# Spreading the gate-row log1p series over generator steps, and the buffering of the RG-LRU block weights

A Trainium2 kernel in Tile, reviewed for correctness before it was run.

## The reference

~~~python
import math
import jax, jax.numpy as jnp
from jax import lax
import numpy as np
D_MODEL = 2048
BATCH = 1
SEQ = 256
DEPTH = 2
DEC_BATCH = 8
DEC_SEQ = 4
PAST_LEN = 2048
PAGE_SIZE = 128
N_EVEN = (DEPTH + 1) // 2
N_ODD = DEPTH // 2
PLE_DIM = 256
D_FF = 4 * D_MODEL
CONV_W = 4
CHUNK = 64
LN_EPS = 1e-5
RMS_EPS = 1e-6
DN_ALPHA = (2 * DEPTH) ** 0.25
DN_BETA = (8 * DEPTH) ** -0.25
A_HEADS = D_MODEL // 256
A_DK = 128
A_DV = 128
A_QK = A_HEADS * A_DK
A_V = A_HEADS * A_DV
LRU_W = D_MODEL // 2
B_BLOCKS = 8
B_BW = LRU_W // B_BLOCKS
LRU_C = 8.0
CONV_CH = 2 * A_QK + A_V + LRU_W
PROJ_E = CONV_CH + A_V + LRU_W + 2 * A_HEADS
MIX_E = A_V + LRU_W
C_HEADS = D_MODEL // 256
C_DK = 128
C_DV = 256
C_QK = C_HEADS * C_DK
C_V = C_HEADS * C_DV
PROJ_O = 2 * C_QK + 2 * C_V + 2 * C_HEADS
kernel_name = "deltanet_rglru_mlstm_hybrid_step"
F32 = jnp.float32
def layer_norm(x, g, b):
    xf = x.astype(F32)
    mu = jnp.mean(xf, -1, keepdims=True)
    var = jnp.mean(jnp.square(xf - mu), -1, keepdims=True)
    return ((xf - mu) * lax.rsqrt(var + LN_EPS) * g.astype(F32) + b.astype(F32)).astype(x.dtype)
def rms_norm(x, w):
    xf = x.astype(F32)
    return xf * lax.rsqrt(jnp.mean(xf * xf, -1, keepdims=True) + RMS_EPS) * w.astype(F32)
def l2_normalize(x):
    xf = x.astype(F32)
    return xf * lax.rsqrt(jnp.sum(xf * xf, -1, keepdims=True) + 1e-6)
def causal_conv(u, buf, w, b):
    T = u.shape[1]
    full = jnp.concatenate([buf.astype(u.dtype), u], axis=1)
    out = sum(full[:, j:j + T] * w[j] for j in range(CONV_W)) + b
    return out, full[:, T:]
def to_chunks(x, L):
    B, T, H = x.shape[:3]
    x = x.reshape((B, T // L, L, H) + x.shape[3:])
    return jnp.moveaxis(x, (1, 3), (0, 2))
def from_chunks(x):
    x = jnp.moveaxis(x, (0, 2), (1, 3))
    B, NC, L, H = x.shape[:4]
    return x.reshape((B, NC * L, H) + x.shape[4:])
def gated_delta_rule(q, k, v, g, beta, s0, L):
    qc, kc, vc = (to_chunks(t.astype(F32), L) for t in (q, k, v))
    gc = jnp.cumsum(to_chunks(g.astype(F32), L), axis=-1)
    bc = to_chunks(beta.astype(F32), L)
    idx = jnp.arange(L)
    tril = idx[:, None] >= idx[None, :]
    decay = jnp.exp(jnp.where(tril, gc[..., :, None] - gc[..., None, :], -jnp.inf))
    kb = kc * bc[..., None]
    m_strict = jnp.where(idx[:, None] > idx[None, :],
                         jnp.einsum('nbhid,nbhjd->nbhij', kb, kc) * decay, 0.0)
    eye = jnp.eye(L, dtype=F32)
    t_inv = lax.linalg.triangular_solve(eye + m_strict, jnp.broadcast_to(eye, m_strict.shape),
                                        left_side=True, lower=True)
    u = jnp.einsum('nbhij,nbhjd->nbhid', t_inv, vc * bc[..., None])
    w = jnp.einsum('nbhij,nbhjd->nbhid', t_inv, kb * jnp.exp(gc)[..., None])
    qk = jnp.einsum('nbhid,nbhjd->nbhij', qc, kc) * decay
    def step(s, xs):
        q_i, k_i, u_i, w_i, qk_i, g_i = xs
        v_new = u_i - jnp.einsum('bhik,bhkv->bhiv', w_i, s)
        o = (jnp.einsum('bhik,bhkv->bhiv', q_i * jnp.exp(g_i)[..., None], s)
             + jnp.einsum('bhij,bhjv->bhiv', qk_i, v_new))
        g_last = g_i[..., -1:]
        s = (s * jnp.exp(g_last)[..., None]
             + jnp.einsum('bhik,bhiv->bhkv', k_i * jnp.exp(g_last - g_i)[..., None], v_new))
        return s, o
    s_fin, o = lax.scan(step, s0.astype(F32), (qc, kc, u, w, qk, gc))
    return from_chunks(o), s_fin
def rg_lru(x, r_pre, i_pre, lam, h0):
    log_a = -LRU_C * jax.nn.sigmoid(r_pre.astype(F32)) * jax.nn.softplus(-lam.astype(F32))
    a = jnp.exp(log_a)
    bx = jnp.sqrt(-jnp.expm1(2.0 * log_a)) * jax.nn.sigmoid(i_pre.astype(F32)) * x.astype(F32)
    bx = bx.at[:, 0].add(a[:, 0] * h0.astype(F32))
    def combine(left, right):
        a1, b1 = left
        a2, b2 = right
        return a1 * a2, a2 * b1 + b2
    _, h = lax.associative_scan(combine, (a, bx), axis=1)
    return h, h[:, -1]
def mlstm_chunked(q, k, v, ig, fg, c0, n0, m0, L):
    qc, kc, vc = (to_chunks(t.astype(F32), L) for t in (q, k, v))
    igc = to_chunks(ig.astype(F32), L)
    bcum = jnp.cumsum(jax.nn.log_sigmoid(to_chunks(fg.astype(F32), L)), axis=-1)
    idx = jnp.arange(L)
    tril = idx[:, None] >= idx[None, :]
    d_intra = jnp.where(tril, bcum[..., :, None] - bcum[..., None, :] + igc[..., None, :], -jnp.inf)
    g_end = bcum[..., -1:] - bcum + igc
    qk = jnp.einsum('nbhtk,nbhsk->nbhts', qc, kc)
    def step(carry, xs):
        c, n, m = carry
        q_i, k_i, v_i, b_i, d_i, ge_i, qk_i = xs
        inter = b_i + m[..., None]
        m_t = jnp.maximum(inter, jnp.max(d_i, -1))
        e = jnp.exp(inter - m_t)
        s = qk_i * jnp.exp(d_i - m_t[..., None])
        num = (e[..., None] * jnp.einsum('bhtk,bhvk->bhtv', q_i, c)
               + jnp.einsum('bhts,bhsv->bhtv', s, v_i))
        den = e * jnp.einsum('bhtk,bhk->bht', q_i, n) + jnp.sum(s, -1)
        h = num / jnp.maximum(jnp.abs(den), jnp.exp(-m_t))[..., None]
        b_last = b_i[..., -1]
        m_new = jnp.maximum(b_last + m, jnp.max(ge_i, -1))
        sc = jnp.exp(b_last + m - m_new)
        w_s = jnp.exp(ge_i - m_new[..., None])
        c = sc[..., None, None] * c + jnp.einsum('bhs,bhsv,bhsk->bhvk', w_s, v_i, k_i)
        n = sc[..., None] * n + jnp.einsum('bhs,bhsk->bhk', w_s, k_i)
        return (c, n, m_new), h
    (c, n, m), h = lax.scan(step, (c0.astype(F32), n0.astype(F32), m0.astype(F32)),
                            (qc, kc, vc, bcum, d_intra, g_end, qk))
    return from_chunks(h), c, n, m
def delta_lru_mixer(x, conv_buf, s_delta, h_lru, w_in, w_conv, b_conv, a_log, dt_bias, norm_w,
                    w_r, b_r, w_i, b_i, lam, w_out, L):
    B, T, _ = x.shape
    proj = x @ w_in
    s1 = CONV_CH
    s2 = s1 + A_V
    s3 = s2 + LRU_W
    s4 = s3 + A_HEADS
    conv_in, z, gate, a_pre, b_pre = jnp.split(proj, [s1, s2, s3, s4], axis=-1)
    conv_out, conv_new = causal_conv(conv_in, conv_buf, w_conv, b_conv)
    q, k, v, xr = jnp.split(conv_out, [A_QK, 2 * A_QK, 2 * A_QK + A_V], axis=-1)
    q = l2_normalize(jax.nn.silu(q).reshape(B, T, A_HEADS, A_DK)) * (A_DK ** -0.5)
    k = l2_normalize(jax.nn.silu(k).reshape(B, T, A_HEADS, A_DK))
    v = jax.nn.silu(v).reshape(B, T, A_HEADS, A_DV)
    g = -jnp.exp(a_log.astype(F32)) * jax.nn.softplus(a_pre.astype(F32) + dt_bias.astype(F32))
    beta = jax.nn.sigmoid(b_pre.astype(F32))
    o, s_new = gated_delta_rule(q, k, v, g, beta, s_delta, L)
    y_a = (rms_norm(o, norm_w) * jax.nn.silu(z.reshape(B, T, A_HEADS, A_DV).astype(F32))).reshape(B, T, A_V)
    xb = xr.reshape(B, T, B_BLOCKS, B_BW)
    r_pre = jnp.einsum('btnc,ncd->btnd', xb, w_r).reshape(B, T, LRU_W) + b_r
    i_pre = jnp.einsum('btnc,ncd->btnd', xb, w_i).reshape(B, T, LRU_W) + b_i
    h, h_last = rg_lru(xr, r_pre, i_pre, lam, h_lru)
    y_b = h * jax.nn.gelu(gate.astype(F32))
    y = jnp.concatenate([y_a, y_b], axis=-1).astype(x.dtype) @ w_out
    return y, conv_new, s_new, h_last
def mlstm_mixer(x, c0, n0, m0, w_in, b_ig, b_fg, norm_w, w_out, L):
    B, T, _ = x.shape
    proj = x @ w_in
    cuts = [C_QK, 2 * C_QK, 2 * C_QK + C_V, 2 * C_QK + 2 * C_V, 2 * C_QK + 2 * C_V + C_HEADS]
    q, k, v, o_pre, ig, fg = jnp.split(proj, cuts, axis=-1)
    q = q.reshape(B, T, C_HEADS, C_DK)
    k = k.reshape(B, T, C_HEADS, C_DK) * (C_DK ** -0.5)
    v = v.reshape(B, T, C_HEADS, C_DV)
    ig = ig.astype(F32) + b_ig.astype(F32)
    fg = fg.astype(F32) + b_fg.astype(F32)
    h, c, n, m = mlstm_chunked(q, k, v, ig, fg, c0, n0, m0, L)
    y = rms_norm(h, norm_w.reshape(C_HEADS, C_DV)) * jax.nn.sigmoid(o_pre.reshape(B, T, C_HEADS, C_DV).astype(F32))
    y = y.reshape(B, T, C_V).astype(x.dtype) @ w_out
    return y, c, n, m
def run_trunk(x, p, conv, delta, lru, mc, mn, mm, W):
    T = x.shape[1]
    L = math.gcd(T, CHUNK)
    conv_o, delta_o, lru_o, mc_o, mn_o, mm_o = [], [], [], [], [], []
    for layer in range(DEPTH):
        j = layer // 2
        if layer % 2 == 0:
            mix, cb, sd, hl = delta_lru_mixer(
                x, conv[j], delta[j], lru[j], W['w_in_e'][j], W['w_conv_e'][j], W['b_conv_e'][j],
                W['a_log_e'][j], W['dt_bias_e'][j], W['delta_norm_e'][j], W['lru_wr_e'][j],
                W['lru_br_e'][j], W['lru_wi_e'][j], W['lru_bi_e'][j], W['lru_lambda_e'][j],
                W['w_out_e'][j], L)
            conv_o.append(cb)
            delta_o.append(sd)
            lru_o.append(hl)
        else:
            mix, c, n, m = mlstm_mixer(
                x, mc[j], mn[j], mm[j], W['w_in_o'][j], W['b_ig_o'][j], W['b_fg_o'][j],
                W['mlstm_norm_o'][j], W['w_out_o'][j], L)
            mc_o.append(c)
            mn_o.append(n)
            mm_o.append(m)
        h = layer_norm(DN_ALPHA * x + mix.astype(x.dtype), W['ln1_g'][layer], W['ln1_b'][layer])
        ff = jnp.square(jax.nn.relu(h @ W['w_up'][layer])) @ W['w_down'][layer]
        h = layer_norm(DN_ALPHA * h + ff, W['ln2_g'][layer], W['ln2_b'][layer])
        gate = jax.nn.sigmoid((h @ W['w_ple_gate'][layer]).astype(F32))
        x = (h.astype(F32) + gate * (p[layer] @ W['w_ple'][layer]).astype(F32)).astype(x.dtype)
    return (x, jnp.stack(conv_o), jnp.stack(delta_o), jnp.stack(lru_o),
            jnp.stack(mc_o), jnp.stack(mn_o), jnp.stack(mm_o))
def setup_inputs(seed: int = 0) -> dict:
    key = jax.random.key(seed)
    ks = iter(jax.random.split(key, 48))
    def nrm(shape, scale):
        return jax.random.normal(next(ks), shape, F32) * scale
    def unif(shape, lo, hi):
        return jax.random.uniform(next(ks), shape, F32, lo, hi)
    d = {}
    d['x_prompt'] = nrm((BATCH, SEQ, D_MODEL), 1.0)
    d['x_sample'] = nrm((DEC_BATCH, DEC_SEQ, D_MODEL), 1.0)
    d['p_prompt'] = nrm((DEPTH, BATCH, SEQ, PLE_DIM), 1.0)
    d['p_sample'] = nrm((DEPTH, DEC_BATCH, DEC_SEQ, PLE_DIM), 1.0)
    d['state_conv'] = nrm((N_EVEN, DEC_BATCH, CONV_W - 1, CONV_CH), 1.0)
    d['state_delta'] = nrm((N_EVEN, DEC_BATCH, A_HEADS, A_DK, A_DV), 0.3)
    d['state_lru'] = nrm((N_EVEN, DEC_BATCH, LRU_W), 0.5)
    d['state_mlstm_c'] = nrm((N_ODD, DEC_BATCH, C_HEADS, C_DV, C_DK), 0.3)
    d['state_mlstm_n'] = nrm((N_ODD, DEC_BATCH, C_HEADS, C_DK), 0.3)
    d['state_mlstm_m'] = unif((N_ODD, DEC_BATCH, C_HEADS), 0.0, 2.0)
    d['w_in_e'] = nrm((N_EVEN, D_MODEL, PROJ_E), D_MODEL ** -0.5)
    d['w_conv_e'] = nrm((N_EVEN, CONV_W, CONV_CH), CONV_W ** -0.5)
    d['b_conv_e'] = nrm((N_EVEN, CONV_CH), 0.01)
    d['a_log_e'] = jnp.log(unif((N_EVEN, A_HEADS), 1.0, 16.0))
    dt = jnp.exp(unif((N_EVEN, A_HEADS), math.log(1e-3), math.log(1e-1)))
    d['dt_bias_e'] = dt + jnp.log(-jnp.expm1(-dt))
    d['delta_norm_e'] = 1.0 + nrm((N_EVEN, A_DV), 0.02)
    d['lru_wr_e'] = nrm((N_EVEN, B_BLOCKS, B_BW, B_BW), B_BW ** -0.5)
    d['lru_br_e'] = nrm((N_EVEN, LRU_W), 0.01)
    d['lru_wi_e'] = nrm((N_EVEN, B_BLOCKS, B_BW, B_BW), B_BW ** -0.5)
    d['lru_bi_e'] = nrm((N_EVEN, LRU_W), 0.01)
    u = unif((N_EVEN, LRU_W), 0.9, 0.999) ** (1.0 / LRU_C)
    d['lru_lambda_e'] = jnp.log(u) - jnp.log1p(-u)
    d['w_out_e'] = nrm((N_EVEN, MIX_E, D_MODEL), MIX_E ** -0.5 * DN_BETA)
    d['w_in_o'] = nrm((N_ODD, D_MODEL, PROJ_O), D_MODEL ** -0.5)
    d['b_ig_o'] = nrm((N_ODD, C_HEADS), 0.1)
    d['b_fg_o'] = jnp.linspace(3.0, 6.0, C_HEADS, dtype=F32)[None, :] + nrm((N_ODD, C_HEADS), 0.1)
    d['mlstm_norm_o'] = 1.0 + nrm((N_ODD, C_V), 0.02)
    d['w_out_o'] = nrm((N_ODD, C_V, D_MODEL), C_V ** -0.5 * DN_BETA)
    d['ln1_g'] = 1.0 + nrm((DEPTH, D_MODEL), 0.02)
    d['ln1_b'] = nrm((DEPTH, D_MODEL), 0.02)
    d['ln2_g'] = 1.0 + nrm((DEPTH, D_MODEL), 0.02)
    d['ln2_b'] = nrm((DEPTH, D_MODEL), 0.02)
    d['w_up'] = nrm((DEPTH, D_MODEL, D_FF), D_MODEL ** -0.5)
    d['w_down'] = nrm((DEPTH, D_FF, D_MODEL), D_FF ** -0.5 * DN_BETA)
    d['w_ple'] = nrm((DEPTH, PLE_DIM, D_MODEL), PLE_DIM ** -0.5 * 0.5)
    d['w_ple_gate'] = nrm((DEPTH, D_MODEL, D_MODEL), D_MODEL ** -0.5)
    return d
def reference(x_prompt, x_sample, p_prompt, p_sample, state_conv, state_delta, state_lru,
              state_mlstm_c, state_mlstm_n, state_mlstm_m, w_in_e, w_conv_e, b_conv_e, a_log_e,
              dt_bias_e, delta_norm_e, lru_wr_e, lru_br_e, lru_wi_e, lru_bi_e, lru_lambda_e, w_out_e,
              w_in_o, b_ig_o, b_fg_o, mlstm_norm_o, w_out_o, ln1_g, ln1_b, ln2_g, ln2_b, w_up, w_down,
              w_ple, w_ple_gate):
    W = dict(w_in_e=w_in_e, w_conv_e=w_conv_e, b_conv_e=b_conv_e, a_log_e=a_log_e,
             dt_bias_e=dt_bias_e, delta_norm_e=delta_norm_e, lru_wr_e=lru_wr_e, lru_br_e=lru_br_e,
             lru_wi_e=lru_wi_e, lru_bi_e=lru_bi_e, lru_lambda_e=lru_lambda_e, w_out_e=w_out_e,
             w_in_o=w_in_o, b_ig_o=b_ig_o, b_fg_o=b_fg_o, mlstm_norm_o=mlstm_norm_o, w_out_o=w_out_o,
             ln1_g=ln1_g, ln1_b=ln1_b, ln2_g=ln2_g, ln2_b=ln2_b, w_up=w_up, w_down=w_down,
             w_ple=w_ple, w_ple_gate=w_ple_gate)
    bp = x_prompt.shape[0]
    z_conv = jnp.zeros((N_EVEN, bp, CONV_W - 1, CONV_CH), x_prompt.dtype)
    z_delta = jnp.zeros((N_EVEN, bp, A_HEADS, A_DK, A_DV), F32)
    z_lru = jnp.zeros((N_EVEN, bp, LRU_W), F32)
    z_c = jnp.zeros((N_ODD, bp, C_HEADS, C_DV, C_DK), F32)
    z_n = jnp.zeros((N_ODD, bp, C_HEADS, C_DK), F32)
    z_m = jnp.zeros((N_ODD, bp, C_HEADS), F32)
    y_prompt, conv_p, delta_p, lru_p, mc_p, mn_p, mm_p = run_trunk(
        x_prompt, p_prompt, z_conv, z_delta, z_lru, z_c, z_n, z_m, W)
    y_sample, conv_s, delta_s, lru_s, mc_s, mn_s, mm_s = run_trunk(
        x_sample, p_sample, state_conv, state_delta, state_lru,
        state_mlstm_c, state_mlstm_n, state_mlstm_m, W)
    return (y_prompt, y_sample, conv_p, delta_p, lru_p, mc_p, mn_p, mm_p,
            conv_s, delta_s, lru_s, mc_s, mn_s, mm_s)
_drawn_inputs = setup_inputs
def setup_inputs(seed=0):
    import zlib
    import numpy as np
    out = dict(_drawn_inputs(seed))
    spreads = {}
    factors = {'delta_norm_e': 8.0, 'lru_br_e': 23.823, 'lru_bi_e': 8.0, 'mlstm_norm_o': 26.267}
    for name, (base, spread) in spreads.items():
        noise = np.random.default_rng([zlib.crc32(name.encode()), seed]).standard_normal(out[name].shape)
        drawn = base * np.exp(spread * noise) if base else spread * noise
        out[name] = __import__('jax').numpy.asarray(drawn.astype(out[name].dtype))
    for name, factor in factors.items():
        out[name] = (out[name] * factor).astype(out[name].dtype)
    return out
~~~

## The kernel before

This version passed the check below.

Parts that the change does not touch are left out, as marked.

~~~python
import math
from contextlib import ExitStack
import numpy as np
import concourse.bass as bass
import concourse.tile as tile
from concourse import mybir
F32 = mybir.dt.float32
F32R = mybir.dt.float32r
I32 = mybir.dt.int32
AF = mybir.ActivationFunctionType
ALU = mybir.AluOpType
PSUM = bass.MemoryType.PSUM
DRAM = bass.MemoryType.DRAM
NP, NS = 256, 32
NT = NP + NS
NW = 312
S0 = NP + 3
ALPHA = 4 ** 0.25
LN_EPS = 1e-5
RMS_EPS = 1e-6
NEG = -1e30
DKS = 128 ** -0.5
LEVELS = 6
C_IDENT = 0
C_MNEG = C_IDENT + 128
C_MSMP = C_MNEG + 128
C_LEV = C_MSMP + 128
# ... lines 28 to 30 left out
C_VONE = C_B8 + 8
C_LAST = C_VONE + 2
# ... lines 33 to 35 left out
C_GATE = C_H64 + 2
C_END = C_GATE + 40
# ... lines 38 to 65 left out
P_WCONV = 0
P_BCONV = P_WCONV + 128
P_BR = P_BCONV + 32
P_BI = P_BR + 8
P_LAM = P_BI + 8
P_H0 = P_LAM + 8
P_DN = P_H0 + 64
P_MN = P_DN + 1
P_LN = P_MN + 16
P_AL = P_LN + 128
P_DT = P_AL + 1
P_IG = P_DT + 1
P_FG = P_IG + 1
P_M0 = P_FG + 1
P_END = P_M0 + 8
# ... lines 81 to 117 left out
def lay_out(a):
# ... lines 119 to 130 left out
    d["smlstm"] = np.ascontiguousarray(np.concatenate([ct, nn], -1))
    d["wri"] = np.ascontiguousarray(
        np.stack([a["lru_wr_e"][0], a["lru_wi_e"][0]], 2))
    d["w_in_e"] = pack_w(a["w_in_e"][0][:, :6144])
# ... lines 135 to 146 left out
OUTS = {
# ... lines 148 to 175 left out
FIRST = (32, 16, 8, 0)
GATES_AT = (5, 1)
LATE = 12
WARM = 9
# ... lines 180 to 184 left out
class Trunk:
    def __init__(self, ctx, tc, t):
        self.ctx, self.tc, self.nc, self.t = ctx, tc, tc.nc, t
        pool = lambda name, bufs, **k: ctx.enter_context(tc.tile_pool(name=name, bufs=bufs, **k))
# ... lines 189 to 203 left out
    def after(self, gens, gen):
        while any(g in self.sides for g in gens):
            yield
        yield from gen
    def finish(self, gens=None):
        for g in list(self.sides if gens is None else gens):
            for _ in g:
                pass
            if g in self.sides:
                self.sides.remove(g)
# ... lines 214 to 227 left out
            for a, b in ((0, 0), (1, 0), (0, 1)):
                self.mm(out, l[a][:, i], r[b][:, j], n == 3 * len(terms), n == 1)
                n -= 1
    def tr(self, out, a):
        n = a.shape[0]
        self.nc.tensor.transpose(out, a, self.ident[:n, :n])
    def pm(self, shape):
        return self.psm.tile(shape, F32, name="m")
    def pair(self, n):
        h, l = (self.xp.tile([128, 16, NT], F32R, name=n + k) for k in "hl")
        return Matrix(h), Matrix(l)
    def row_space(self, *names):
        buf = [self.xp.tile([128, 16, NT], F32, name=n) for n in names]
        at = [0]
        def take(parts=8):
            i = at[0]
            at[0] += 1
            return buf[i // 16][:parts, i % 16]
        return take
    def split(self, hi, lo, src):
        s = self.nc.scalar.copy(hi, src)
        return self.nc.vector.tensor_sub(lo, src, hi.bitcast(F32)), s
    def rsqrt(self, lp, x, name):
        y, e, q = (lp.tile([128, 2], F32, name=f"rsqrt_{name}{n}") for n in "yeq")
        self.ts(y.bitcast(I32), x.bitcast(I32), 1, ALU.logical_shift_right)
        self.ts(y.bitcast(I32), y.bitcast(I32), -1, ALU.mult, 0x5f3759df, ALU.add)
        self.tt(e, x, y, ALU.mult)
        self.tt(e, e, y, ALU.mult)
        self.ts(e, e, -1.0, ALU.add, 0.72371755, ALU.mult)
        self.stt(q, e, -0.82820779, e, ALU.add, ALU.mult)
        self.stt(q, q, 0.71596592, e, ALU.add, ALU.mult)
        self.stt(q, q, -0.69087494, e, ALU.add, ALU.mult)
        self.stt(y, q, 1.0, y, ALU.add, ALU.mult)
        return y
    def newton(self, y, x, w):
        self.stt(w, y, -0.5, y, ALU.mult, ALU.mult)
        self.tt(w, w, x, ALU.mult)
        self.stt(y, w, 1.5, y, ALU.add, ALU.mult)
    def log1p_exp_neg_abs(self, x, tmp):
        e, d, s, w, q = (tmp() for _ in range(5))
        self.act(e, x, AF.Abs)
        self.act(e, e, AF.Exp, scale=-1.0)
        self.ts(d, e, 2.0, ALU.add)
        self.nc.vector.reciprocal(d, d)
        self.tt(s, e, d, ALU.mult)
        self.tt(w, s, s, ALU.mult)
        self.ts(q, w, 1.0 / 17, ALU.mult)
        for n in (15, 13, 11, 9, 7, 5, 3):
            self.stt(q, q, 1.0 / n, w, ALU.add, ALU.mult)
        self.stt(q, q, 1.0, s, ALU.add, ALU.mult)
        return q
    def slabs(self):
        t = self.t
        full = lambda w, m: [t[w][m, kb] for kb in range(t[w].shape[1])]
        def group(ws, gates=None, at=0):
            ws = [full(*w) for w in ws]
            order = [w[0] for w in ws] + [w[1] for w in ws]
            return order if gates is None else order[:at] + [gates] + order[at:]
        for layer in range(2):
            if layer == 0:
                gates, ms = t["w_ab"], []
                for h in range(8):
                    ms += [("w_in_e", m) for m in (32 + h, 16 + h, 8 + h, h)]
                for n in range(8):
                    ms += [("w_in_e", m) for m in (24 + n, 40 + n)]
            else:
                gates, ms = t["w_if"], []
                for h in range(8):
                    ms += [("w_in_o", m) for m in (8 + h, h, 16 + 2 * h, 17 + 2 * h)]
                ms += [("w_in_o", m) for m in range(32, 48)]
            if layer == 0:
                first = [t["w_first"][i] for i in range(8)]
                first.insert(GATES_AT[0], gates)
            else:
                first = group(ms[:4], gates, GATES_AT[1])
            for w in first:
                yield w, False
            for m in ms[4:]:
                for w in full(*m):
                    yield w, False
            seq = group([("w_out_e" if layer == 0 else "w_out_o", m) for m in range(4)])
            for m in range(4, 16):
                seq += full("w_out_e" if layer == 0 else "w_out_o", m)
            seq += [t[f"w_ple{layer}"][i] for i in range(2)]
            for blk in range(4):
                up = [(f"w_up{layer}", blk * 16 + m) for m in range(16)]
                if blk == 0:
                    seq += group(up[:4])
                for m in up[4 if blk == 0 else 0:]:
                    seq += full(*m)
                for m in range(16):
                    seq += full(f"w_down{layer}", m)[2 * blk:2 * blk + 2]
            seq += [t[f"w_ple{layer}"][i] for i in range(2, 4)]
            seq += group([(f"w_gate{layer}", m) for m in range(4)])
            for m in range(4, 16):
                seq += full(f"w_gate{layer}", m)
            for w in seq:
                yield w, True
    def convert(self, src, extra, parts=1, between=None):
# ... lines 327 to 329 left out
        hi = pools[0].tile([128, 8, 128], F32R, name="hi")
# ... lines 331 to 336 left out
        lo = pools[1].tile([128, 8, 128], F32R, name="lo")
        raw = self.rawp.tile([128, 8, 128], F32, name="raw")
# ... lines 339 to 369 left out
    def gemm(self, x, nkb=2):
        acc = self.acc.tile([128, NT], F32, name="acc")
# ... lines 372 to 377 left out
    def gemms(self, x, outer=0, between=None):
        accs = [self.acc.tile([128, NT], F32, name="acc") for _ in range(4)]
# ... lines 380 to 399 left out
    def first(self, x, between):
        accs = [self.acc.tile([128, NT], F32, name="acc") for _ in range(4)]
# ... lines 402 to 427 left out
    def products(self, x, outer=0, between=None):
        yield from self.gemms(x, outer, between)
        while True:
            yield self.gemm(x)
# ... lines 432 to 449 left out
    def load(self):
        nc, t = self.nc, self.t
        self.todo = self.slabs()
        self.mean = self.cst.tile([128, 128], F32, name="mean")
# ... lines 454 to 458 left out
        x = self.xp.tile([128, 16, NT], F32, name="bh")
        self.raw_x = Matrix(x)
        p = self.cst.tile([128, P_END], F32, name="params")
        c = self.cst.tile([128, C_END], F32, name="consts")
# ... lines 463 to 478 left out
        self.tiny = self.cst.tile([128, 2], F32, name="tiny")
# ... lines 480 to 492 left out
    def scratch(self, layer):
        sm = self.sm
        T = lambda n, s, d=F32: sm.tile([128, *s], d, name=n, bufs=1)
# ... lines 496 to 505 left out
    def tmp(self):
        return self.sm.tile([128, NT], F32, name="tmp", bufs=4)
    def stats_add(self, m):
        y = self.Y[:, m]
        if m == 0:
            self.act(self.s2, y, AF.Square)
            self.nc.vector.tensor_copy(self.s1, y)
            return
        sq = self.tmp()
        self.act(sq, y, AF.Square)
        if m < 15:
# ... lines 517 to 519 left out
    def ple(self, half, i):
        ph, pl = self.php
        hi, lo = self.ahead.pop(0)
        for j in range(4):
            acc = (self.psm if i else self.acc).tile([128, NT], F32, name="m" if i else "acc")
# ... lines 525 to 530 left out
    def layer_norm(self, which, out):
# ... lines 532 to 554 left out
        with self.tc.manual_schedule(engines={mybir.EngineType.DVE, mybir.EngineType.Activation}):
# ... lines 556 to 565 left out
            for _ in self.ple(which, 0):
                pass
            for m in range(2):
                d = self.tt(y(m, 1), y(m, 1), bc(a, 1), ALU.mult)
# ... lines 570 to 575 left out
        with self.behind():
            for _ in self.ple(which, 1):
                pass
            for m in range(4, 16, 2):
                tiles(m)
# ... lines 581 to 596 left out
    def mlp(self, x, f):
        accs = self.products(x, 5)
        for blk in range(4):
# ... lines 600 to 604 left out
            for m in range(16):
                acc = next(accs)
                q = self.tmp()
                self.act(q, acc, AF.Relu)
                self.tt(q, q, q, ALU.mult)
# ... lines 610 to 615 left out
    def gate(self, x, out):
        accs = self.products(x, 5)
        for m in range(16):
            acc = next(accs)
            g = self.tmp()
            self.act(g, acc, AF.Tanh, scale=0.5)
            self.stt(g, g, 1.0, self.Z[:, m], ALU.add, ALU.mult)
            self.stt(g, g, 0.5, self.Y[:, m], ALU.mult, ALU.add)
            if out is None:
                self.nc.sync.dma_start(self.t["y"][m], g)
            else:
                self.split(out[0](m), out[1](m), g)
    def conv(self, lp, acc, c):
        nc, p = self.nc, self.p
        w = lambda j: p[:, P_WCONV + 4 * c + j:P_WCONV + 4 * c + j + 1]
        x = self.cin[self.ncin % len(self.cin)]
        self.ncin += 1
        nc.gpsimd.dma_start(x[:, S0:], self.t["sconv"][c])
        nc.scalar.copy(x[:, 3:S0], acc[:, :NP])
        nc.scalar.copy(x[:, S0:].rearrange("p (b t) -> p b t", t=7)[:, :, 3:7],
                       acc[:, NP:].rearrange("p (b t) -> p b t", t=4))
        nc.gpsimd.dma_start(self.t["conv"][c], x[:, NP:])
        out = lp.tile([128, S0 + 56], F32, name="cv")
        o = out[:, :NW]
        self.act(o, x[:, 3:3 + NW], AF.Identity, bias=p[:, P_BCONV + c:P_BCONV + c + 1], scale=w(3))
        for j in range(3):
            self.stt(o, x[:, j:j + NW], w(j), o, ALU.mult, ALU.add)
        return out
    def smp(self, ap):
        return ap[..., S0:].rearrange("p (b t) -> p b t", t=7)[:, :, 0:4]
    def perm(self, ap):
        return ap.rearrange("p (g b) t -> p g b t", g=2)
    def silu2(self, lp, out, x):
        t = lp.tile([128, NW], F32, name="silu", bufs=1)[:, :x.shape[-1]]
        self.act(t, x, AF.Tanh, scale=0.5)
        self.stt(out, t, 1.0, x, ALU.add, ALU.mult)
    def decay_row(self, h):
        if h < 8:
            self.gcb[h] = self.gp.tile([128, NT], F32, name="gcb", bufs=3)
            self.rowlast = self.nc.sync.dma_start(self.gcb[h], self.dgc[h:h + 1].to_broadcast([128, NT]))
    def delta_gates(self, acc, lp, T):
        nc, p, c = self.nc, self.p, self.c
        acc = yield from self.gate_rows(acc, T)
        rg = T(40)
        nc.vector.memset(rg, 0.0)
        x, sp, g, rst = T(), T(), T(), T()
        nc.scalar.dma_start(rst, self.t["rows"][:, 0])
        self.act(x, acc[0:8], AF.Identity, bias=p[0:8, P_DT:P_DT + 1])
        be = rg[32:40]
        self.act(be, acc[32:40], AF.Tanh, scale=0.5)
        self.ts(be, be, 1.0, ALU.add, 0.5, ALU.mult)
        l = self.log1p_exp_neg_abs(x, T)
        self.ts(sp, x, 0.0, ALU.max)
        self.stt(sp, l, 2.0, sp, ALU.mult, ALU.add)
        ea = lp.tile([8, 1], F32, name="ea")
        with self.behind(self.xlast):
            self.act(ea, p[0:8, P_AL:P_AL + 1], AF.Exp)
        self.ts(g, sp, ea, ALU.mult, -1.0, ALU.mult)
        gc = rg[0:8]
        nc.vector.tensor_tensor_scan(out=gc, data0=rst, data1=g, initial=0.0, op0=ALU.mult, op1=ALU.add)
        self.dgc = self.dr.tile([8, NT], F32, name="dgc")
        nc.scalar.dma_start(self.dgc, gc)
        gl = T()[:, :NS].rearrange("h (b t) -> h b t", t=4)
        gs = gc[:, NP:].rearrange("h (b t) -> h b t", t=4)
        nc.vector.tensor_copy(gl, gs[:, :, 3:4].to_broadcast([8, 8, 4]))
        ds = self.dr.tile([3, 8, 8, 4], F32, name="dds")
        for n, r in enumerate((gs, be[:, NP:].rearrange("h (b t) -> h b t", t=4), gl)):
            nc.scalar.dma_start(ds[n].rearrange("b h t -> h b t"), r)
        for _ in range(LATE):
            yield
        for h in range(3):
            self.decay_row(h)
        tp = self.pm([128, 2, 40])
        for ch in range(2):
            self.tr(tp[:, ch], rg[:, ch * 128:(ch + 1) * 128])
        tg = lp.tile([128, 2, 40], F32, name="tg")
        nc.vector.tensor_copy(tg, tp)
        gT, self.bT = tg[:, :, 0:8], tg[:, :, 32:40]
        K = lambda n: lp.tile([128, 2, 8], F32, name=n)
        self.ngT, self.egT, self.negT, self.wT, self.eglB = K("ngT"), K("egT"), K("negT"), K("wT"), K("eglB")
        self.ts(self.ngT, gT, -1.0, ALU.mult)
        self.act(self.egT, gT, AF.Exp)
        self.ts(self.negT, self.egT, -1.0, ALU.mult)
        yield
        pl = self.pm([128, 2, 8])
        self.mm(pl, c[:, C_LAST:C_LAST + 128], gT)
        self.act(self.eglB, pl, AF.Exp)
        self.tt(self.wT, pl, gT, ALU.subtract)
        s = self.act(self.wT, self.wT, AF.Exp)
        self.rs = lp.tile([128, 3, 2], F32, name="rs")
        with self.behind([s]):
            for n in range(3):
                nc.scalar.dma_start(self.rs[:, n], ds[n].rearrange("(g b) h t -> (b h t) g", g=2))
    def invert(self, lp, mt, levels, res):
        nc, c = self.nc, self.c
        bc = lambda m: m[:, None, :].to_broadcast([128, 2, 128])
        const = lambda at, n: c[:, at:at + n]
        X, full = (lp.tile([128, 2, 128], F32, name=n) for n in ("X", "full"))
        def masked(lev):
            cm = lp.tile([128, 2, 128], F32, name="cm")
            self.tt(cm, mt, bc(self.lev[lev]), ALU.mult)
            return cm
        def times(l, r, w, name):
# ... lines 719 to 723 left out
            ps = lp.tile([128, 2, w], F32, name=name)
# ... lines 725 to 731 left out
        def flip(t):
            f = lp.tile([128, 2, 32], F32, name="f32")
# ... lines 734 to 738 left out
        t = lp.tile([128, 2, 32], F32, name="t32")
        u = lp.tile([128, 2, 32], F32, name="f32")
# ... lines 741 to 752 left out
        if levels > 5:
            u = lp.tile([128, 2, 64], F32, name="t64")
# ... lines 755 to 766 left out
            ps = lp.tile([128, 2, 64], F32, name="q64")
# ... lines 768 to 781 left out
    def sumsq(self, lp, out, src):
        junk = lp.tile([128, 256], F32, name="junk", bufs=1)[:, :src.shape[-1]]
        self.act(junk, src, AF.Square, accum_out=out)
    def delta_scales(self, lp, ssk, beta, w):
        K = lambda n: lp.tile([128, 2], F32, name=n)
# ... lines 787 to 794 left out
    def delta_f(self, lp, ssq, mo):
        K = lambda n: lp.tile([128, 2], F32, name=n)
# ... lines 797 to 800 left out
    def delta_head(self, lp, h, kq, v, z, out):
# ... lines 802 to 814 left out
        K = lambda n: lp.tile([128, 2], F32, name=n)
        B = lambda n, **k: lp.tile([128, 2, 128], F32, name=n, **k)
# ... lines 817 to 840 left out
        mq = lp.tile([128, 2, 2, 128], F32, name="mq")
# ... lines 842 to 849 left out
        res = []
        yield from self.invert(lp, mq[:, :, 0], LEVELS, res)
        X = res[0]
        yield
# ... lines 854 to 891 left out
        yt = lp.tile([128, NP], F32, name="yt", bufs=1)
        self.stt(yt, pt.rearrange("p c t -> p (c t)"), self.dnh, z[:, :NP], ALU.mult, ALU.mult)
        self.split(out[0](h)[:, :NP], out[1](h)[:, :NP], yt)
    def windows(self, lp, n, shape):
        win = [lp.tile([128, *shape, 60], F32, name=f"win{i}", bufs=1) for i in range(n)]
# ... lines 897 to 899 left out
    def delta_sample(self, lp, win, out):
        nc, c = self.nc, self.c
        K = lambda n: lp.tile([128, 2], F32, name=n)
        B = lambda n, **k: lp.tile([128, 2, 128], F32, name=n, **k)
# ... lines 904 to 936 left out
        mq = lp.tile([128, 2, 2, 128], F32, name="mq")
# ... lines 938 to 946 left out
        res = []
        yield from self.invert(lp, mq[:, :, 0], 2, res)
        X = res[0]
        kd = self.parts_by_head(lp, "kd", ksc)
# ... lines 951 to 953 left out
        def load(h, g):
            s = lp.tile([128, 4, 128], F32, name="S", bufs=4)
# ... lines 956 to 992 left out
        yt = lp.tile([128, 2, 4, 8, 4], F32, name="yt", bufs=1)
# ... lines 994 to 1002 left out
    def delta_states(self, lp):
        nc, c = self.nc, self.c
        order = [(2 * m + i, g) for m in range(4) for g in range(2) for i in range(2)]
        def load(j):
            h, g = order[j]
            s = lp.tile([128, 4, 128], F32, name="S", bufs=3)
            nc.gpsimd.dma_start(s, self.t["sdelta"][h, :, 4 * g:4 * g + 4])
            return s
        def rows(m):
            out = []
            for src, parts in ((self.kd, ((0, 0, 2), (64, 0, 2))), (self.yd, ((0, 0, 1), (32, 0, 2), (96, 1, 1)))):
                dst = lp.tile([128, 2, 128], F32, name=f"rows{len(out)}", bufs=2)
# ... lines 1015 to 1022 left out
        for m in range(4):
            kg, yg = pairs.pop(0)
            if m < 3:
                pairs.append(rows(m + 1))
            for g in range(2):
                y4 = lp.tile([128, 4, 128], F32R, name="y4", bufs=1)
                self.tt(y4, yg[:, g:g + 1].to_broadcast([128, 4, 128]),
                        c[:, C_B4:C_B4 + 4][:, :, None].to_broadcast([128, 4, 128]), ALU.mult)
                for i in range(2):
                    j = 4 * m + 2 * g + i
                    h, g = order[j]
                    s = states.pop(0)
                    kh = lp.tile([128, 128], F32R, name="kh", bufs=2)
                    self.act(kh, kg[:, g], AF.Copy, scale=c[:, C_H2 + i:C_H2 + i + 1])
                    for _ in range(2):
                        yield
                    pu = self.pm([128, 4, 128])
                    self.mm(pu, kh, y4)
                    for b in range(4):
                        self.stt(s[:, b], s[:, b], self.eglS[:, h, 4 * g + b:4 * g + b + 1], pu[:, b],
                                 ALU.mult, ALU.add)
                    nc.gpsimd.dma_start(self.t["delta_s"][h, :, 4 * g:4 * g + 4], s)
                    for _ in range(3):
                        yield
                    if j < 14:
                        states.append(load(j + 2))
    def parts_by_head(self, lp, name, src):
        dst = self.dr.tile([4, 2, 4, 8, 256], F32, name=name)
        for n in range(2):
            part = lp.tile([128, 2, 128], F32R, name="cm")
            if n == 0:
                self.nc.scalar.copy(part, src)
                hi = part
            else:
                self.nc.vector.tensor_sub(part, src, hi.bitcast(F32))
            for b in range(4):
                self.nc.sync.dma_start(dst[:, n, b],
                                       part[32 * b:32 * b + 32].bitcast(F32).rearrange("p g d -> p (g d)"))
        return dst
    def lru_consts(self, lp):
        p = self.p
        K = lambda n, w: lp.tile([128, w], F32, name=n)
        hb = K("hb", 16)
        self.ts(hb, p[:, P_BR:P_BR + 16], 0.5, ALU.mult)
        self.hbr, self.hbi = hb[:, 0:8], hb[:, 8:16]
        lam = p[:, P_LAM:P_LAM + 8]
        at = [0]
        def tmp():
            at[0] += 1
            return K(f"lm{at[0]}", 8)
        l = self.log1p_exp_neg_abs(lam, tmp)
        self.nsp4 = K("nsp4", 8)
        self.ts(self.nsp4, lam, -1.0, ALU.mult, 0.0, ALU.max)
        self.stt(self.nsp4, l, 2.0, self.nsp4, ALU.mult, ALU.add)
        self.sp4 = K("sp4", 8)
        self.ts(self.sp4, self.nsp4, 4.0, ALU.mult)
        self.ts(self.nsp4, self.nsp4, -4.0, ALU.mult)
        self.hl = lp.tile([128, 8, 9], F32, name="hl")
    def gelu(self, lp, acc):
        sq, g2 = (lp.tile([128, NT], F32, name=n) for n in ("lsq", "lg2"))
        self.act(sq, acc, AF.Square)
        self.stt(sq, sq, 1.0 / 0.044715, acc, ALU.add, ALU.mult)
        self.act(sq, sq, AF.Tanh, scale=0.044715 * math.sqrt(2 / math.pi))
        self.stt(g2, sq, 1.0, acc, ALU.add, ALU.mult)
        return g2
    def lru_block(self, lp, n, xr, gates, out):
        nc, p = self.nc, self.p
        T = lambda nm, w=NW, **k: lp.tile([128, S0 + 56], F32, name=nm, **k)[:, :w]
        w = lp.tile([128, 2, 128], F32, name="wri")
        with self.behind([self.rowlast]):
            nc.sync.dma_start(w, self.t["wri"][n])
        for _ in range(4 if n < 7 else 2):
            yield
        x = xr[:, :NW]
        pr, pi = self.pm([128, NW]), self.pm([128, NW])
        self.mm(pr, w[:, 0], x)
        self.mm(pi, w[:, 1], x)
        full = lambda nm: lp.tile([128, S0 + 56], F32, name=nm)
        af, uf, hf = full("lru_a"), full("lu"), full("lh")
        a, u, hh = af[:, :NW], uf[:, :NW], hf[:, :NW]
        t, z = T("lla"), T("lz")
        k = slice(n, n + 1)
        self.act(t, pr, AF.Tanh, bias=self.hbr[:, k], scale=0.5)
        self.act(u, pi, AF.Tanh, bias=self.hbi[:, k], scale=0.5)
        self.stt(u, u, 1.0, x, ALU.add, ALU.mult)
        self.act(a, t, AF.Exp, bias=self.nsp4[:, k], scale=self.nsp4[:, k])
        self.act(t, t, AF.Tanh, bias=self.sp4[:, k], scale=self.sp4[:, k])
        self.act(z, a, AF.Square)
        self.stt(z, z, 1.0, t, ALU.add, ALU.mult)
        yield
        r, q = T("lr"), t
        self.act(r, z, AF.Ln, bias=self.tiny[:, 0:1])
        self.act(r, r, AF.Exp, scale=-0.5)
        self.newton(r, z, q)
        self.tt(z, z, r, ALU.mult)
        self.stt(u, u, 0.5, z, ALU.mult, ALU.mult)
        first = lambda ap: self.smp(ap)[:, :, 0]
        ah = lp.tile([128, 8], F32, name="lah")
        self.tt(ah, first(af), p[:, P_H0 + 8 * n:P_H0 + 8 * n + 8], ALU.mult)
        self.tt(first(uf), first(uf), ah, ALU.add)
        nc.vector.memset(first(af), 0.0)
        nc.vector.tensor_tensor_scan(out=hh, data0=a, data1=u, initial=0.0, op0=ALU.mult, op1=ALU.add)
        yield
        while n not in gates:
            yield
        g2 = gates[n]
        nc.scalar.copy(self.hl[:, n, 0:1], hh[:, NP - 1:NP])
        nc.scalar.copy(self.hl[:, n, 1:9], self.smp(hf)[:, :, 3])
        self.stt(g2[:, :NP], g2[:, :NP], 0.5, hh[:, :NP], ALU.mult, ALU.mult)
        gs = g2[:, NP:].rearrange("p (b t) -> p b t", t=4)
        self.stt(gs, gs, 0.5, self.smp(hf), ALU.mult, ALU.mult)
        self.split(out[0](8 + n), out[1](8 + n), g2)
    def layer0_mixer(self, x, n_out):
        nc, tc, t = self.nc, self.tc, self.t
        with ExitStack() as ctx:
            lp = ctx.enter_context(tc.tile_pool(name="l0", bufs=1))
            dp = self.gp = ctx.enter_context(tc.tile_pool(name="dh", bufs=2))
            self.gcb = {}
            lr = ctx.enter_context(tc.tile_pool(name="lru", bufs=1))
            self.dnh = lp.tile([128, 1], F32, name="dnh")
            self.ks = lp.tile([128, 3, 2, 4, 8, 4], F32, name="ks")
            self.zs = lp.tile([128, 2, 4, 8, 4], F32, name="zs")
            self.gcs = lp.tile([128, 2, 4, 8, 4], F32, name="gcs")
            self.eglS = self.cst.tile([128, 8, 8], F32, name="eglS")
            self.cin = [lp.tile([128, S0 + 56], F32, name=f"cin{i}") for i in range(2)]
# ... lines 1148 to 1158 left out
            for h in range(8):
                z = dp.tile([128, NT], F32, name="z", bufs=3)
                self.silu2(dp, z, next(accs))
                v = dp.tile([128, S0 + 56], F32, name="v")
                cv = self.conv(dp, next(accs), 16 + h)
                self.silu2(dp, v[:, :NW], cv[:, :NW])
                if h == 1:
                    self.finish(side)
                    out += self.pair(n_out)
                    with self.behind(self.xlast):
                        self.ts(self.dnh, self.p[:, P_DN:P_DN + 1], 0.5, ALU.mult)
                        self.lru_consts(lp)
                if h >= 2:
                    self.finish([heads[h - 2]])
                kq = dp.tile([128, 2, S0 + 56], F32, name="kq")
                for i, mt in ((0, 8 + h), (1, h)):
                    cv = self.conv(dp, next(accs), mt)
                    self.silu2(dp, kq[:, i, :NW], cv[:, :NW])
                heads.append(self.after(side, self.delta_head(dp, h, kq, v, z, out)))
                self.sides.append(heads[-1])
            heads.append(self.after(heads[6:7], self.delta_sample(dp, win, out)))
            self.sides.append(heads[-1])
            gates = {}
            for n in range(8):
                xr = self.conv(dp, next(accs), 24 + n)
                self.sides.append(self.lru_block(lr, n, xr, gates, out))
                gates[n] = self.gelu(lr, next(accs))
            self.finish(heads)
            self.finish()
            nc.sync.dma_start(t["lru"], self.hl)
        return out
    def max_row(self, h):
        if h < 8:
            self.ngb[h] = self.gp.tile([128, NT], F32, name="ngb")
            self.nc.sync.dma_start(self.ngb[h], self.dng[h:h + 1].to_broadcast([128, NT]))
    def mlstm_gates(self, acc, lp, T):
        nc, p, c = self.nc, self.p, self.c
        bt = lambda ap: ap.rearrange("h (b t) -> h b t", t=4)
        b4 = lambda ap: bt(ap[:, NP:])
        acc = yield from self.gate_rows(acc, T)
        rm = T(72)
        nc.vector.memset(rm, 0.0)
        ig, fg, ls, B, d1, g, m, rst, rmx, ng = (T() for _ in range(10))
        nc.scalar.dma_start(rst, self.t["rows"][:, 1])
        nc.scalar.dma_start(rmx, self.t["rows"][:, 2])
        self.act(ig, acc[0:8], AF.Identity, bias=p[0:8, P_IG:P_IG + 1])
        nc.vector.tensor_copy(fg, acc[32:40])
        self.ts(fg, fg, p[0:8, P_FG:P_FG + 1], ALU.add)
        l = self.log1p_exp_neg_abs(fg, T)
        self.ts(ls, fg, 0.0, ALU.min)
        self.stt(ls, l, -2.0, ls, ALU.mult, ALU.add)
        nc.vector.tensor_tensor_scan(out=B, data0=rst, data1=ls, initial=0.0, op0=ALU.mult, op1=ALU.add)
        a = rm[0:8]
        self.tt(a, ig, B, ALU.subtract)
        m0 = p[0:8, P_M0:P_M0 + 8]
        nc.vector.tensor_copy(d1, a)
        self.ts(d1[:, 0:1], d1[:, 0:1], 0.0, ALU.max)
        self.tt(b4(d1)[:, :, 0], b4(d1)[:, :, 0], m0, ALU.max)
        nc.vector.tensor_tensor_scan(out=g, data0=rmx, data1=d1, initial=0.0, op0=ALU.add, op1=ALU.max)
        self.tt(m, B, g, ALU.add)
        nc.vector.tensor_copy(rm[32:40], g)
        nc.vector.tensor_copy(rm[64:72], m)
        mo = lp.tile([8, 9], F32, name="mout")
        nc.vector.tensor_copy(mo[:, 0:1], m[:, NP - 1:NP])
        nc.vector.tensor_copy(mo[:, 1:9], b4(m)[:, :, 3])
        nc.scalar.dma_start(self.t["mm"], mo)
        self.ts(ng, g, -1.0, ALU.mult)
        self.dng = self.dr.tile([8, NT], F32, name="dng")
        nc.scalar.dma_start(self.dng, ng)
        mg, nm, wr = (bt(T()[:, :NS]) for _ in range(3))
        sc = T()[:, :8]
        self.tt(mg, m0[:, :, None].to_broadcast([8, 8, 4]), b4(g), ALU.subtract)
        self.ts(nm, b4(m), -1.0, ALU.mult)
        self.tt(wr, b4(a), b4(g)[:, :, 3:4].to_broadcast([8, 8, 4]), ALU.subtract)
        self.tt(sc, m0, b4(g)[:, :, 3], ALU.subtract)
        ds = self.dr.tile([3, 8, 8, 4], F32, name="mds")
        for n, r in enumerate((b4(a), mg, nm)):
            nc.scalar.dma_start(ds[n].rearrange("b h t -> h b t"), r)
        dw = self.dr.tile([8, 8, 4], F32, name="dw")
        nc.scalar.dma_start(dw, wr)
        dsc = self.dr.tile([8, 8], F32, name="dsc")
        nc.scalar.dma_start(dsc, sc)
        for _ in range(LATE):
            yield
        tp = self.pm([128, 2, 72])
        for ch in range(2):
            self.tr(tp[:, ch], rm[:, ch * 128:(ch + 1) * 128])
        tg = lp.tile([128, 2, 72], F32, name="mtg")
        nc.vector.tensor_copy(tg, tp)
        self.aT = tg[:, :, 0:8]
        self.emT = lp.tile([128, 2, 8], F32, name="emT")
        self.act(self.emT, tg[:, :, 64:72], AF.Exp, scale=-1.0)
        yield
        pl = self.pm([128, 8])
        self.mm(pl, c[:, C_LAST:C_LAST + 128], tg[:, 1, 32:40])
        self.wT = lp.tile([128, 2, 8], F32, name="mwT")
        gl = lp.tile([128, 8], F32, name="mgl")
# ... lines 1256 to 1260 left out
        self.rs = lp.tile([128, 3, 2], F32, name="mrs")
        self.w4 = lp.tile([128, 8], F32, name="w4")
        self.scB = lp.tile([128, 8, 8], F32, name="scB")
# ... lines 1264 to 1274 left out
    def mlstm_f(self, lp, ss, den, em):
        K = lambda n: lp.tile([128, 2], F32, name=n)
# ... lines 1277 to 1283 left out
    def mlstm_head(self, lp, h, kq, v, win):
# ... lines 1285 to 1296 left out
        k4 = lp.tile([128, 4, 32], F32, name="k4", bufs=1)
        v4 = lp.tile([128, 2, 4, 32], F32, name="v4", bufs=1)
# ... lines 1299 to 1307 left out
        vt = [lp.tile([128, 2, 258], F32R, name=n, bufs=1) for n in ("vh", "vl")]
# ... lines 1309 to 1311 left out
        ksc = lp.tile([128, 256], F32, name="junk", bufs=1).rearrange("p (c d) -> p c d", c=2)
        kp = [lp.tile([128, 2, 128], F32R, name=n, bufs=1) for n in ("kph", "kpl")]
# ... lines 1314 to 1316 left out
        D = lp.tile([128, 3, 128], F32, name="D", bufs=1)
# ... lines 1318 to 1327 left out
        sp = [lp.tile([128, 3, 128], F32R, name=n, bufs=1) for n in ("sTh", "sTl")]
# ... lines 1329 to 1333 left out
        kw, k2 = (lp.tile([128, 128], F32, name=n, bufs=1) for n in ("kw", "k2"))
        kh = lp.tile([128, 128], F32R, name="khr", bufs=1)
        self.act(kw, pt[:, 0], AF.Copy, scale=self.w4[:, h:h + 1])
        v2 = lp.tile([128, 258], F32R, name="v2")
# ... lines 1338 to 1347 left out
        K = lambda n: lp.tile([128, 2], F32, name=n)
# ... lines 1349 to 1352 left out
        hn = lp.tile([128, 2, 257], F32, name="hn", bufs=1)
# ... lines 1354 to 1363 left out
        so = lp.tile([128, 257], F32, name="cs", bufs=1)
# ... lines 1365 to 1374 left out
        for g in range(2):
            yield
            cn = lp.tile([128, 4, 257], F32, name="cn", bufs=3)
# ... lines 1378 to 1387 left out
            k8 = lp.tile([128, 4, 128], F32R, name="k8", bufs=1)
# ... lines 1389 to 1398 left out
    def mlstm_sample(self, lp):
        nc, c = self.nc, self.c
        rs = self.rs
        K = lambda n: lp.tile([128, 2], F32, name=n)
# ... lines 1403 to 1408 left out
        hn = lp.tile([128, 2, 257], F32, name="hn", bufs=1)
        vt = lp.tile([128, 4, 257], F32, name="cn", bufs=3)[:, 0:2]
        nc.gpsimd.memset(vt[:, :, 256:257], 1.0)
        D = lp.tile([128, 3, 128], F32, name="D", bufs=1)
# ... lines 1413 to 1442 left out
    def layer1_mixer(self, x, n_out):
        nc, tc, t = self.nc, self.tc, self.t
        with ExitStack() as ctx:
            lp = ctx.enter_context(tc.tile_pool(name="l1", bufs=1))
            dp = self.gp = ctx.enter_context(tc.tile_pool(name="mh", bufs=2))
            self.ngb = {}
            self.mnh = lp.tile([128, 16], F32, name="mnh")
            self.ts(self.mnh, self.p[:, P_MN:P_MN + 16], 0.5, ALU.mult)
            Z = self.Zm = lp.tile([128, 16, NT], F32, name="mZ")
            self.ksr = lp.tile([128, 2, 2, 4, 8, 4], F32, name="ksr")
            self.vsr = lp.tile([128, 2, 2, 4, 8, 4], F32, name="vsr")
            self.ngs = lp.tile([128, 2, 4, 8, 4], F32, name="ngs")
            self.seen = lp.tile([128, 2, 257], F32, name="seen")
            ts = lp.tile([128, 10, NS], F32, name="ts")
# ... lines 1457 to 1463 left out
            for h in range(8):
                if h >= 2:
                    self.finish([heads[h - 2]])
                kq = dp.tile([128, 2, NT], F32, name="mkq")
                v = dp.tile([128, 2, NT], F32, name="mv")
# ... lines 1469 to 1478 left out
            for m in range(16):
                acc = next(accs)
                self.finish(heads[:m // 2 + 1] if m < late else None)
                g = dp.tile([128, NT], F32, name="og")
# ... lines 1483 to 1492 left out
    def run(self):
        self.load()
        x, names = self.A, "ab"
        for layer in range(2):
# ... lines 1497 to 1500 left out
            with self.tc.tile_pool(name=f"sm{layer}", bufs=2) as self.sm, \
                    self.tc.tile_pool(name=f"ex{layer}", bufs=1 + layer) as self.ex, ExitStack() as late:
                self.scratch(layer)
                if layer == 0:
                    self.late = self.delta_states(late.enter_context(self.tc.tile_pool(name="up", bufs=1)))
# ... lines 1506 to 1516 left out
def kernel(**inputs):
    import concourse.bacc as bacc
    from concourse.bass_utils import run_bass_kernel_spmd
    arrays = lay_out({k: np.asarray(v) for k, v in inputs.items()})
    nc = bacc.Bacc("TRN2", target_bir_lowering=False, num_devices=1)
    aps = {}
    for name, a in arrays.items():
        aps[name] = nc.dram_tensor(f"in_{name}", a.shape, mybir.dt.from_np(a.dtype), kind="ExternalInput").ap()
    for name, shape in OUTS.items():
        aps[name] = nc.dram_tensor(f"out_{name}", shape, F32, kind="ExternalOutput").ap()
# ... lines 1527 to 1530 left out
~~~

## The change

The polynomial that gives log1p(exp(-|x|)) for the softplus gates becomes a generator, so the layer-0 gate rows no longer put one long run of small DVE operations between the evacuations of the first projections. `delta_gates` passes the pauses on to the trunk's stepping. The two callers that have no need of them run the generator to its end, and the result is handed over in `self.log1p`. The RG-LRU gate weights `wri` get two slots, so the load for block n+1 can start while block n is still using its own.

~~~diff
--- before.py
+++ after.py
@@ -271,12 +271,15 @@
         self.nc.vector.reciprocal(d, d)
         self.tt(s, e, d, ALU.mult)
         self.tt(w, s, s, ALU.mult)
         self.ts(q, w, 1.0 / 17, ALU.mult)
+        yield
         for n in (15, 13, 11, 9, 7, 5, 3):
             self.stt(q, q, 1.0 / n, w, ALU.add, ALU.mult)
+            if n % 4 == 3:
+                yield
         self.stt(q, q, 1.0, s, ALU.add, ALU.mult)
-        return q
+        self.log1p = q
     def slabs(self):
         t = self.t
         full = lambda w, m: [t[w][m, kb] for kb in range(t[w].shape[1])]
         def group(ws, gates=None, at=0):
@@ -663,9 +666,10 @@
         self.act(x, acc[0:8], AF.Identity, bias=p[0:8, P_DT:P_DT + 1])
         be = rg[32:40]
         self.act(be, acc[32:40], AF.Tanh, scale=0.5)
         self.ts(be, be, 1.0, ALU.add, 0.5, ALU.mult)
-        l = self.log1p_exp_neg_abs(x, T)
+        yield from self.log1p_exp_neg_abs(x, T)
+        l = self.log1p
         self.ts(sp, x, 0.0, ALU.max)
         self.stt(sp, l, 2.0, sp, ALU.mult, ALU.add)
         ea = lp.tile([8, 1], F32, name="ea")
         with self.behind(self.xlast):
@@ -1069,9 +1073,11 @@
         at = [0]
         def tmp():
             at[0] += 1
             return K(f"lm{at[0]}", 8)
-        l = self.log1p_exp_neg_abs(lam, tmp)
+        for _ in self.log1p_exp_neg_abs(lam, tmp):
+            pass
+        l = self.log1p
         self.nsp4 = K("nsp4", 8)
         self.ts(self.nsp4, lam, -1.0, ALU.mult, 0.0, ALU.max)
         self.stt(self.nsp4, l, 2.0, self.nsp4, ALU.mult, ALU.add)
         self.sp4 = K("sp4", 8)
@@ -1087,9 +1093,9 @@
         return g2
     def lru_block(self, lp, n, xr, gates, out):
         nc, p = self.nc, self.p
         T = lambda nm, w=NW, **k: lp.tile([128, S0 + 56], F32, name=nm, **k)[:, :w]
-        w = lp.tile([128, 2, 128], F32, name="wri")
+        w = lp.tile([128, 2, 128], F32, name="wri", bufs=2)
         with self.behind([self.rowlast]):
             nc.sync.dma_start(w, self.t["wri"][n])
         for _ in range(4 if n < 7 else 2):
             yield
@@ -1203,9 +1209,11 @@
         nc.scalar.dma_start(rmx, self.t["rows"][:, 2])
         self.act(ig, acc[0:8], AF.Identity, bias=p[0:8, P_IG:P_IG + 1])
         nc.vector.tensor_copy(fg, acc[32:40])
         self.ts(fg, fg, p[0:8, P_FG:P_FG + 1], ALU.add)
-        l = self.log1p_exp_neg_abs(fg, T)
+        for _ in self.log1p_exp_neg_abs(fg, T):
+            pass
+        l = self.log1p
         self.ts(ls, fg, 0.0, ALU.min)
         self.stt(ls, l, -2.0, ls, ALU.mult, ALU.add)
         nc.vector.tensor_tensor_scan(out=B, data0=rst, data1=ls, initial=0.0, op0=ALU.mult, op1=ALU.add)
         a = rm[0:8]
~~~

## The check

The check is the build for the chip, then a run in the instruction-level simulator with its race detector on. The run must end, and the outputs must be finite and agree with the reference within bounds. The ways it can end:

A. it passes
B. a data race: two accesses to the same memory (SBUF, PSUM or DRAM) that nothing orders, a PSUM bank conflict among them
C. a semaphore race: a wait that different increments can meet, or an increment or clear that is not ordered with a wait and can change what the wait sees
D. deadlock or hang: instructions wait on each other for ever, whether the build finds the cycle, the simulator stops, or the run times out
E. NaN or inf turns up in an output or on the way
F. wrong values: finite, but they differ from the reference by more than the check allows
G. a read of memory that was never written or still holds another tile's data, or an access out of bounds
H. the build refuses the kernel: no space, an operand or instruction that the hardware rules do not allow, or a check of the builder such as low-precision accumulation
I. the chip stops the program with an error

## The review, before the run

**Generator conversion.** A caller left as `l = self.log1p_exp_neg_abs(...)` would receive a generator object and fail at trace time. The three visible callers are all changed. `delta_gates` is already a generator and uses `yield from`. `lru_consts` and `mlstm_gates` drain it with `for _ in ...: pass`, so they emit the same instructions in the same order as before. `mlstm_gates` adds no yields, so layer 1 keeps its step count.

**The shared attribute `self.log1p`.** It could be overwritten between its assignment and its read. There is no yield between `self.log1p = q` and the end of the generator, and `l = self.log1p` follows at once in each caller. `lru_consts` runs at `h == 1` after `self.finish(side)`, when `delta_gates` has ended. Layer 1 is later still. Safe.

**Count of new pauses.** There is one after `1/17`. The test `n % 4 == 3` holds for 15, 11, 7 and 3, giving four more. `delta_gates` therefore yields five more times, on top of `LATE = 12`. Every consumer of its results is gated. Each head is wrapped in `self.after(side, ...)`, which waits until the side leaves `self.sides`, and `h == 1` drains the side with `self.finish(side)`. If the steps do not suffice, the remainder is emitted in one run at that drain, in program order. This costs time and leaves the results alone.

**PSUM held across the pauses.** `acc[0:8]` and `acc[32:40]` are both read before `yield from`. Nothing after it touches `acc`, so no accumulator is held longer. The `pm` tiles `tp` and `pl` are still first written after the `LATE` loop.

**Row scratch.** `e, d, s, w, q` come from `T()`, which hands out a fresh row each time, and the number of calls is unchanged. The rows live in `xp` buffers whose names may return in `out += self.pair(n_out)`. That call stands after `self.finish(side)`, so all row accesses are traced before the new owner's first write. Tile orders the reuse.

**Row order and DRAM.** `dgc` is written by `nc.scalar.dma_start(self.dgc, gc)` and read by `decay_row` afterwards. `ds` is likewise written before `self.rs` reads it. Tile tracks both dependencies. The edge `self.behind(self.xlast)` on `ea` still points to earlier work, so the later emission makes no cycle.

**`wri` with two slots.** The tile is written by one SP DMA and read by `mm(pr, ...)` and `mm(pi, ...)` of the same block. With two slots, block n+2 waits for block n's matmuls instead of n+1 waiting for n's. This only relaxes a wait. The `rowlast` edge is unchanged, and the last decay rows do not depend on any `wri` load. No new slot cycle appears.

**SBUF space.** This is the place that deserves the least trust. `[128, 2, 128]` fp32 is 1 KiB per partition, so the second slot adds 1 KiB to the layer-0 `lru` pool while `l0` and `dh` are open. Each `[128, 16, NT]` buffer is 18 KiB. The Trainium skill's SBUF page gives about 208 KiB usable per partition. `bufs=1 + layer` for `ex` suggests that layer 0 is the tighter layer. The pool sizes needed for a full sum are in code not shown, so 1 KiB cannot be proved to fit. It is small beside the weight slabs of 4 KiB and the extra-slab pool, and nothing visible shows layer 0 within 1 KiB of the limit.

**Numerics and initialisation.** The series runs the same terms in the same order. `q` is written by `1.0 / 17` before the loop reads it. Dtypes, shapes and masks are untouched.

Chances: A 0.84, B 0.02, C 0.01, D 0.03, E 0.005, F 0.015, G 0.01, H 0.065, I 0.005.

Forecast: A.

## The result

The version passed the check.

## An earlier try

An earlier version of this change read memory that it had not written, or went out of bounds:

~~~text
RuntimeError: Attempt to read data for sbuf tensor bh_92 (id: 9) accessed memory that's uninitialized
~~~

From that version to this one:

~~~diff
--- before.py
+++ after.py
@@ -168,19 +168,19 @@
         np.ascontiguousarray(r["mm"][:, 0]).reshape(1, 1, 8),
         np.ascontiguousarray(cs.transpose(2, 3, 0, 1)).reshape(1, 8, 3, 4096),
         np.ascontiguousarray(r["delta_s"].transpose(2, 0, 1, 3)).reshape(1, 8, 8, 128, 128),
         np.ascontiguousarray(r["lru"][:, :, 1:].transpose(2, 1, 0)).reshape(1, 8, 1024),
         np.ascontiguousarray(ct[..., :256].transpose(2, 0, 3, 1)).reshape(1, 8, 8, 256, 128),
         np.ascontiguousarray(ct[..., 256].transpose(2, 0, 1)).reshape(1, 8, 8, 128),
         np.ascontiguousarray(r["mm"][:, 1:].T).reshape(1, 8, 8),
     )
 FIRST = (32, 16, 8, 0)
-GATES_AT = (4, 1)
+GATES_AT = (5, 1)
 LATE = 12
 WARM = 9
 class Matrix:
     def __init__(self, tile):
         self.tile = tile
     def __call__(self, k):
         return self.tile[:, k]
 class Trunk:
     def __init__(self, ctx, tc, t):
~~~

## Which parts matter

Each of these was run through the same check:

- the change without its part at lines 1091 to 1091 (from `w = lp.tile([128, 2, 128], F32, name="wri")`) of the kernel before: passed the check

## Why

**Evidence.** The version passed. It also passed without the second `wri` slot, so that slot is not needed for a correct result. An earlier try differed only in `GATES_AT`, with `(4, 1)` in place of `(5, 1)`, and failed on an uninitialised read of `bh_92`. The pauses therefore work with the gate slab at index 5.

**Gate slab position.** `first.insert(GATES_AT[0], gates)` puts the gate slab among eight `w_first` slabs. At 4 it stands before `w_first[4]`; at 5 it stands after it. The change leaves `(5, 1)` alone. The name `bh` is given to the raw input tile in `load`, and `pair` and `row_space` build tiles from names passed in. Which of these is `bh_92`, and why one place earlier reads unwritten bytes, rests on left-out lines such as those of `load` and `first`. The runs show that the position matters, not the mechanism.

**Pauses.** There is one yield before the loop. `n % 4 == 3` holds for 15, 11, 7 and 3, so four more follow. These five move the later part of `delta_gates` to later steps. The consumers are held back by `self.after(side, self.delta_head(...))`, and `self.finish(side)` at `h == 1` emits whatever is left. That drain precedes `out += self.pair(n_out)`, so new tiles drawn from `xp` there come after every row access in code order. The heads that write these tiles through `out` are held by `self.after(side, ...)` as well, and Tile gives a slot at the first write, so the drain is not the only thing that orders the reuse.

**The accumulator.** The activations that read `acc[0:8]` and `acc[32:40]` stand before `yield from self.log1p_exp_neg_abs(x, T)`. The pauses do not lengthen the accumulator's use.

**The shared result.** `self.log1p = q` is the generator's last statement, and no yield lies between it and `l = self.log1p`. The two other callers drain the generator with `for _ in ...: pass`. Without the drain in `lru_consts`, no instruction of the series would be emitted there. `l` would be the layer-0 gate row, 8 partitions by `NT` columns, beside operands of 128 by 8. In `mlstm_gates` it would be the small tile left by `lru_consts` (neither run).

**Rows.** `T()` gives each caller a fresh row through `at[0] += 1`, and the number of calls is unchanged, so a pause cannot make two values share a row. `nc.vector.memset(rg, 0.0)` still writes all 40 partitions before the transposes read them. Without it, partitions 8 to 31 would be transposed unwritten unless something else had filled them (not run).

**`wri`.** One DMA writes each tile, and the two matmuls of the same block read it. At 2 × 128 × 4 bytes, the second slot costs 1 KiB per partition. The build accepted it, so the space suffices; how much is left is not shown.

**Numerics.** The terms and their order are unchanged, and `q` is written by the `1.0 / 17` step before the loop reads it.

**Not settled.** No time was printed, so whether the pauses or the slot help is open. No run has the extra slot without the pauses, and none has `(4, 1)` without them.

## On a chip

No run on a chip is shown. The Trainium skill's ScalarE page gives `exp` a table budget of 400 ULP, so the `Exp` step feeding the series may differ there from the simulator's figures; nothing shown says how the simulator evaluates it. Engine overlap and any saving from the pauses are likewise open.

## The review in hindsight

The forecast was right. The step that decided it was tracing the pauses against their consumers: five yields, heads gated by `self.after(side, ...)`, and the drain by `self.finish(side)` before `out += self.pair(n_out)`. The check that no yield separates `self.log1p = q` from its read closed the other real suspicion.

The place given the least trust, the extra 1 KiB for `wri`, could not be proved from the lines shown, and the build has settled it. The run without that slot shows that it was never a condition for correctness.

One gap is real but did no harm. The initialisation check covered only `q`. The earlier try shows that this area is sensitive to where the gate slab stands in the weight stream, through a tile named `bh`. The review discussed the lifetime of the row buffers without asking who writes a `bh` tile before it is read. The lines that would answer this are mostly left out. The line `first.insert(GATES_AT[0], gates)` is visible, but the change does not touch it.

## What to carry to other kernels

When a helper becomes a generator, check that every caller drains it or passes its yields on, and that nothing can pause between storing a shared result and reading it. Count the new pauses and find the drain that bounds them before any buffer changes owner. Where work is paced against a stream of slabs, treat a slab's place in the stream as part of correctness: here, with the pauses in, moving the gate slab one place earlier led to an uninitialised read.
